# Final layer-norm statistics for the split gather/dense token tiles: initialising the statistics buffer

A Trainium2 kernel in Tile, reviewed for correctness before it was run.

## The reference

~~~python
import jax, jax.numpy as jnp
from jax import lax
import numpy as np
D_MODEL = 2048
BATCH = 1
SEQ = 512
DEPTH = 1
HEAD_DIM = 128
ROPE_THETA = 10000.0
BLOCK = 128
A_PATTERNS = ((128, 1), (512, 4), (2048, 16))
A_HEADS_PER_GROUP = 4
A_GROUPS = len(A_PATTERNS)
A_HEADS = A_HEADS_PER_GROUP * A_GROUPS
A_QKV = A_HEADS * HEAD_DIM
A_OUT = A_HEADS_PER_GROUP * HEAD_DIM
B_Q_HEADS = 8
B_KV_HEADS = 2
B_GROUP = B_Q_HEADS // B_KV_HEADS
B_WINDOW = 128
B_Q = B_Q_HEADS * HEAD_DIM
B_KV = B_KV_HEADS * HEAD_DIM
IN_COLS = 3 * A_QKV + B_Q + 2 * B_KV + 2 * D_MODEL
PEER_HEADS = 8
PEER_QDIM = 256
PEER_HALF = PEER_QDIM // 2
N_KEYS = 128
N_EXPERTS = N_KEYS * N_KEYS
PEER_TOPK = 16
PEER_CHUNK = 128
PLE_DIM = 256
LN_EPS = 1e-5
DN_ALPHA = (2 * DEPTH) ** 0.25
DN_BETA = (8 * DEPTH) ** -0.25
kernel_name = "hybrid_dilated_swa_peer_deepnorm"
def layer_norm(x, g, b):
    xf = x.astype(jnp.float32)
    mu = jnp.mean(xf, axis=-1, keepdims=True)
    var = jnp.mean(jnp.square(xf - mu), axis=-1, keepdims=True)
    return ((xf - mu) * lax.rsqrt(var + LN_EPS) * g.astype(jnp.float32) + b.astype(jnp.float32)).astype(x.dtype)
def rope_tables(seq):
    inv = 1.0 / (ROPE_THETA ** (jnp.arange(0, HEAD_DIM, 2, dtype=jnp.float32) / HEAD_DIM))
    ang = jnp.arange(seq, dtype=jnp.float32)[:, None] * inv[None, :]
    return jnp.cos(ang), jnp.sin(ang)
def apply_rope(t, cos, sin):
    t1, t2 = jnp.split(t.astype(jnp.float32), 2, axis=-1)
    c = cos[:, None, :]
    s = sin[:, None, :]
    return jnp.concatenate([t1 * c - t2 * s, t1 * s + t2 * c], axis=-1).astype(t.dtype)
def banded_causal_attention(q, k, v, max_dist, sink=None):
    L, hd = q.shape[-2], q.shape[-1]
    nb = -(-L // BLOCK)
    pad = nb * BLOCK - L
    if pad:
        q = jnp.pad(q, [(0, 0)] * (q.ndim - 2) + [(0, pad), (0, 0)])
        k = jnp.pad(k, [(0, 0)] * (k.ndim - 2) + [(0, pad), (0, 0)])
        v = jnp.pad(v, [(0, 0)] * (v.ndim - 2) + [(0, pad), (0, 0)])
    lead = k.shape[:-2]
    qb = q.reshape(*q.shape[:-2], nb, BLOCK, hd)
    def band(t):
        tb = t.reshape(*lead, nb, BLOCK, hd)
        prev = jnp.concatenate([jnp.zeros_like(tb[..., :1, :, :]), tb[..., :-1, :, :]], axis=-3)
        return jnp.concatenate([prev, tb], axis=-2)
    kb, vb = band(k), band(v)
    s = jnp.einsum('...gnqd,...nkd->...gnqk', qb, kb,
                   preferred_element_type=jnp.float32) * (hd ** -0.5)
    qpos = jnp.arange(nb)[:, None, None] * BLOCK + jnp.arange(BLOCK)[None, :, None]
    kpos = jnp.arange(nb)[:, None, None] * BLOCK - BLOCK + jnp.arange(2 * BLOCK)[None, None, :]
    dist = qpos - kpos
    mask = (dist >= 0) & (dist <= max_dist) & (kpos >= 0)
    s = jnp.where(mask, s, -jnp.inf)
    m = jnp.max(s, axis=-1)
    if sink is not None:
        m = jnp.maximum(m, sink)
    pr = jnp.exp(s - m[..., None])
    l = jnp.sum(pr, axis=-1)
    denom = l + jnp.exp(sink - m) if sink is not None else l
    o = jnp.einsum('...gnqk,...nkd->...gnqd', pr, vb.astype(jnp.float32)) / denom[..., None]
    o = o.reshape(*o.shape[:-3], nb * BLOCK, hd)[..., :L, :]
    m = m.reshape(*m.shape[:-2], nb * BLOCK)[..., :L]
    l = l.reshape(*l.shape[:-2], nb * BLOCK)[..., :L]
    return o, m, l
def dilated_group_attention(q, k, v, window, dil):
    Bn, H, S, hd = q.shape
    L = S // dil
    def gather(t):
        return t.reshape(Bn, H, L, dil, hd).transpose(0, 1, 3, 2, 4)
    o, m, l = banded_causal_attention(gather(q)[..., None, :, :], gather(k), gather(v), window // dil)
    o = o[..., 0, :, :].transpose(0, 1, 3, 2, 4).reshape(Bn, H, S, hd)
    m = m[..., 0, :].transpose(0, 1, 3, 2).reshape(Bn, H, S)
    l = l[..., 0, :].transpose(0, 1, 3, 2).reshape(Bn, H, S)
    return o, m, l
def hybrid_mixer(h, cos, sin, w_in, sinks, w_branch_a, w_branch_b, w_out):
    Bn, S, _ = h.shape
    z = h @ w_in
    cuts = [int(c) for c in np.cumsum([A_QKV, A_QKV, A_QKV, B_Q, B_KV, B_KV, D_MODEL])]
    qa, ka, va, qb, kb, vb, ga, gb = jnp.split(z, cuts, axis=-1)
    def heads_a(t):
        t = t.reshape(Bn, S, A_GROUPS, A_HEADS_PER_GROUP, HEAD_DIM)
        return t.transpose(2, 0, 3, 1, 4)
    qa = heads_a(apply_rope(qa.reshape(Bn, S, A_HEADS, HEAD_DIM), cos, sin))
    ka = heads_a(apply_rope(ka.reshape(Bn, S, A_HEADS, HEAD_DIM), cos, sin))
    va = heads_a(va)
    os_, ms_, ls_ = [], [], []
    for g, (window, dil) in enumerate(A_PATTERNS):
        o, m, l = dilated_group_attention(qa[g], ka[g], va[g], window, dil)
        os_.append(o)
        ms_.append(m)
        ls_.append(l)
    os_, ms_, ls_ = jnp.stack(os_), jnp.stack(ms_), jnp.stack(ls_)
    wts = ls_ * jnp.exp(ms_ - jnp.max(ms_, axis=0, keepdims=True))
    o_a = jnp.sum(wts[..., None] * os_, axis=0) / jnp.sum(wts, axis=0)[..., None]
    o_a = o_a.transpose(0, 2, 1, 3).reshape(Bn, S, A_OUT).astype(h.dtype)
    qb = apply_rope(qb.reshape(Bn, S, B_Q_HEADS, HEAD_DIM), cos, sin)
    qb = qb.reshape(Bn, S, B_KV_HEADS, B_GROUP, HEAD_DIM).transpose(0, 2, 3, 1, 4)
    kb = apply_rope(kb.reshape(Bn, S, B_KV_HEADS, HEAD_DIM), cos, sin).transpose(0, 2, 1, 3)
    vb = vb.reshape(Bn, S, B_KV_HEADS, HEAD_DIM).transpose(0, 2, 1, 3)
    sink = sinks.astype(jnp.float32).reshape(B_KV_HEADS, B_GROUP, 1, 1)
    o_b, _, _ = banded_causal_attention(qb, kb, vb, B_WINDOW - 1, sink)
    o_b = o_b.transpose(0, 3, 1, 2, 4).reshape(Bn, S, B_Q).astype(h.dtype)
    merged = jax.nn.sigmoid(ga) * (o_a @ w_branch_a) + jax.nn.sigmoid(gb) * (o_b @ w_branch_b)
    return merged @ w_out
def peer_ffn(h, wq, subkeys, u_tab, v_tab):
    Bn, S, D = h.shape
    T = Bn * S
    xt = h.reshape(T, D)
    q = (xt @ wq).reshape(T, PEER_HEADS, 2, PEER_HALF)
    s = jnp.einsum('thcd,hcnd->thcn', q, subkeys, preferred_element_type=jnp.float32)
    top_s, top_i = lax.top_k(s, PEER_TOPK)
    cand = top_s[:, :, 0, :, None] + top_s[:, :, 1, None, :]
    best_s, best_c = lax.top_k(cand.reshape(T, PEER_HEADS, PEER_TOPK * PEER_TOPK), PEER_TOPK)
    i1 = jnp.take_along_axis(top_i[:, :, 0], best_c // PEER_TOPK, axis=-1)
    i2 = jnp.take_along_axis(top_i[:, :, 1], best_c % PEER_TOPK, axis=-1)
    expert = i1 * N_KEYS + i2
    gate = jax.nn.softmax(best_s, axis=-1)
    nc = T // PEER_CHUNK
    def chunk(args):
        xc, ec, gc = args
        u = u_tab[ec]
        act = jax.nn.gelu(jnp.einsum('cd,chkd->chk', xc, u, preferred_element_type=jnp.float32),
                          approximate=False)
        w = (gc * act).astype(v_tab.dtype)
        return jnp.einsum('chk,chkd->cd', w, v_tab[ec])
    out = lax.map(chunk, (xt.reshape(nc, PEER_CHUNK, D),
                          expert.reshape(nc, PEER_CHUNK, PEER_HEADS, PEER_TOPK),
                          gate.reshape(nc, PEER_CHUNK, PEER_HEADS, PEER_TOPK)))
    return out.reshape(Bn, S, D).astype(h.dtype)
def setup_inputs(seed: int = 0) -> dict:
    key = jax.random.key(seed)
    ks = jax.random.split(key, 18)
    f = jnp.float32
    def nrm(k, shape, scale):
        return jax.random.normal(k, shape, f) * scale
    return {
        "x": nrm(ks[0], (BATCH, SEQ, D_MODEL), 1.0),
        "p": nrm(ks[1], (DEPTH, BATCH, SEQ, PLE_DIM), 1.0),
        "w_in": nrm(ks[2], (DEPTH, D_MODEL, IN_COLS), D_MODEL ** -0.5),
        "sinks": nrm(ks[3], (DEPTH, B_Q_HEADS), 0.5),
        "w_branch_a": nrm(ks[4], (DEPTH, A_OUT, D_MODEL), A_OUT ** -0.5),
        "w_branch_b": nrm(ks[5], (DEPTH, B_Q, D_MODEL), B_Q ** -0.5),
        "w_out": nrm(ks[6], (DEPTH, D_MODEL, D_MODEL), DN_BETA * D_MODEL ** -0.5),
        "ln1_g": 1.0 + nrm(ks[7], (DEPTH, D_MODEL), 0.02),
        "ln1_b": nrm(ks[8], (DEPTH, D_MODEL), 0.02),
        "peer_wq": nrm(ks[9], (DEPTH, D_MODEL, PEER_HEADS * PEER_QDIM), D_MODEL ** -0.5),
        "peer_subkeys": nrm(ks[10], (DEPTH, PEER_HEADS, 2, N_KEYS, PEER_HALF), PEER_HALF ** -0.5),
        "peer_u": nrm(ks[11], (DEPTH, N_EXPERTS, D_MODEL), D_MODEL ** -0.5),
        "peer_v": nrm(ks[12], (DEPTH, N_EXPERTS, D_MODEL), DN_BETA * PEER_HEADS ** -0.5),
        "ple_gate": nrm(ks[13], (DEPTH, D_MODEL, D_MODEL), D_MODEL ** -0.5),
        "ple_proj": nrm(ks[14], (DEPTH, PLE_DIM, D_MODEL), DN_BETA * PLE_DIM ** -0.5),
        "ln2_g": 1.0 + nrm(ks[15], (DEPTH, D_MODEL), 0.02),
        "ln2_b": nrm(ks[16], (DEPTH, D_MODEL), 0.02),
    }
def reference(x, p, w_in, sinks, w_branch_a, w_branch_b, w_out, ln1_g, ln1_b,
              peer_wq, peer_subkeys, peer_u, peer_v, ple_gate, ple_proj, ln2_g, ln2_b):
    cos, sin = rope_tables(x.shape[1])
    for i in range(DEPTH):
        mix = hybrid_mixer(x, cos, sin, w_in[i], sinks[i], w_branch_a[i], w_branch_b[i], w_out[i])
        h1 = layer_norm(DN_ALPHA * x + mix, ln1_g[i], ln1_b[i])
        ffn = peer_ffn(h1, peer_wq[i], peer_subkeys[i], peer_u[i], peer_v[i])
        ple = jax.nn.sigmoid(h1 @ ple_gate[i]) * (p[i] @ ple_proj[i])
        x = layer_norm(DN_ALPHA * h1 + ffn + ple, ln2_g[i], ln2_b[i])
    return x
_drawn_inputs = setup_inputs
def setup_inputs(seed=0):
    import zlib
    import numpy as np
    out = dict(_drawn_inputs(seed))
    spreads = {}
    factors = {'sinks': 8.0, 'ln2_g': 2.748, 'ln2_b': 2.901}
    for name, (base, spread) in spreads.items():
        noise = np.random.default_rng([zlib.crc32(name.encode()), seed]).standard_normal(out[name].shape)
        drawn = base * np.exp(spread * noise) if base else spread * noise
        out[name] = __import__('jax').numpy.asarray(drawn.astype(out[name].dtype))
    for name, factor in factors.items():
        out[name] = (out[name] * factor).astype(out[name].dtype)
    return out
~~~

## The kernel before

This version read memory that it had not written, or went out of bounds:

~~~text
RuntimeError: Attempt to read data for sbuf tensor st2_15212 (id: 2220) accessed memory that's potentially conflicting with
  - pj_hi_8939 (line 472, id: 1143)
~~~

Parts that the change does not touch are left out, as marked.

~~~python
import math
from contextlib import ExitStack
import concourse.bass as bass
import concourse.tile as tile
from concourse import mybir
from concourse.masks import make_identity
from concourse._compat import with_exitstack
F32 = mybir.dt.float32
F32R = mybir.dt.float32r
BF16 = mybir.dt.bfloat16
U32 = mybir.dt.uint32
AF = mybir.ActivationFunctionType
ALU = mybir.AluOpType
AX = mybir.AxisListType
PSUM = bass.MemoryType.PSUM
DRAM = bass.MemoryType.DRAM
P = 128
T = 512
D = 2048
KB = D // P
NT = T // P
GX = 64
T0 = P + GX
TD = T - T0
NB = TD // 16
HG = P + P * GX // P
SC = 128.0 ** -0.5
ALPHA = 2.0 ** 0.25
EPS = 1e-5
NEG = -3.0e38
GE = 8
HK = 128
# ... lines 33 to 59 left out
):
    nc = tc.nc
    gp = ctx.enter_context(tc.tile_pool(name="gp", bufs=1))
    wp = ctx.enter_context(tc.tile_pool(name="wp", bufs=3))
    pp = ctx.enter_context(tc.tile_pool(name="pp", bufs=8, space=PSUM))
    dp = ctx.enter_context(tc.tile_pool(name="dp", bufs=1, space=DRAM))
    ident = gp.tile([P, P], F32, name="ident")
# ... lines 67 to 69 left out
    def bank(name, dt=F32):
        return pp.tile([P, 512], dt, tag="ps", name=name)
    last_lo = [None]
    def load_split(src, name, n=1024, eng=None):
        raw = wp.tile([P, 1024], F32, tag="raw", name=f"raw_{name}")
        nc.sync.dma_start(raw[:, :n], src)
        hi = wp.tile([P, 1024], F32R, tag="whi", name=f"whi_{name}")
        lo = wp.tile([P, 1024], F32R, tag="wlo", name=f"wlo_{name}")
# ... lines 78 to 84 left out
    def slots(name):
        hi = gp.tile([P, KB, T], F32R, tag="slot_hi", name=f"{name}_hi")
        lo = gp.tile([P, KB, T], F32R, tag="slot_lo", name=f"{name}_lo")
# ... lines 88 to 103 left out
    for u in range(KB // 2):
        raw = wp.tile([P, 1024], F32, tag="raw", name=f"raw_x{u}")
# ... lines 106 to 119 left out
    op = s1.enter_context(tc.tile_pool(name="op", bufs=1))
    tp = s1.enter_context(tc.tile_pool(name="tp", bufs=17))
    sp = s1.enter_context(tc.tile_pool(name="sp", bufs=3))
    o_hi = op.tile([P, 12, T], F32R, name="o_hi")
    o_lo = op.tile([P, 12, T], F32R, name="o_lo")
    def t2k(name, dt=F32):
        return tp.tile([P, T], dt, tag="t2k", name=name)
    sa = ExitStack()
    ap_ = sa.enter_context(tc.tile_pool(name="ap", bufs=1))
    vp = sa.enter_context(tc.tile_pool(name="vp", bufs=2))
    rope_t = ap_.tile([P, 2, T], F32, name="rope_t")
    nc.sync.dma_start(rope_t, rope)
    mask_t = ap_.tile([P, 11 * P], F32, name="mask_t")
    nc.sync.dma_start(mask_t, masks)
    sink_t = ap_.tile([P, 8], F32, name="sink_t")
# ... lines 135 to 178 left out
    def a_v(j):
# ... lines 180 to 189 left out
        v = vp.tile([P, NT, 384], F32, tag="v", name=f"v{j}")
# ... lines 191 to 193 left out
    def a_scores(j, qk):
        m = sp.tile([P, 3, NT], F32, tag="m", name=f"m{j}")
# ... lines 196 to 215 left out
        nm = sp.tile([P, NT], F32, tag="nm", name=f"nm{j}")
# ... lines 217 to 219 left out
        l = sp.tile([P, 3, NT], F32, tag="l", name=f"l{j}")
# ... lines 221 to 227 left out
        f = sp.tile([P, NT], F32, tag="f", name=f"f{j}")
# ... lines 229 to 257 left out
    vb = vp.tile([P, NT, 384], F32, tag="v", name="vb")
# ... lines 259 to 270 left out
    def b_scores(h, q):
        c = h // 4
        k = kbs[c]
        m = sp.tile([P, NT], F32, tag="bm", name=f"bm{h}")
# ... lines 275 to 290 left out
        nm = sp.tile([P, NT], F32, tag="bnm", name=f"bnm{h}")
        nc.vector.tensor_scalar(nm, m, SC, sink_t[:, h:h + 1], op0=ALU.mult, op1=ALU.max)
        e = sp.tile([P, NT], F32, tag="be", name=f"be{h}")
        nc.scalar.activation(e, nm, AF.Exp, bias=sink_t[:, h:h + 1], scale=-1.0)
        nc.vector.tensor_scalar_mul(nm, nm, -1.0)
        l = sp.tile([P, NT], F32, tag="bl", name=f"bl{h}")
# ... lines 297 to 341 left out
    AHEAD = 2
# ... lines 343 to 345 left out
    mp = s1.enter_context(tc.tile_pool(name="mp", bufs=11))
    def branch(cb, g):
# ... lines 348 to 356 left out
        m = mp.tile([P, T], F32, tag="mg", name=f"mg{cb}") if cb < 11 else t2k(f"mg{cb}")
# ... lines 358 to 372 left out
    h1d = dp.tile([NT, P, D], F32, name="h1d")
    base = dp.tile([NT, P, D], F32, name="base")
    gd = dp.tile([P // GE, P, NB, GE * 16], F32, name="gd")
    lg = gp.tile([P, HG], F32, name="h1g_gate")
    eidx = gp.tile([P, HG], U32, name="eidx")
    act = gp.tile([P, HG], F32, name="act")
    hp = s2.enter_context(tc.tile_pool(name="hp", bufs=1))
    rp = s2.enter_context(tc.tile_pool(name="rp", bufs=2))
    s4 = ExitStack()
    kp = s4.enter_context(tc.tile_pool(name="kp", bufs=1))
    s3 = ExitStack()
    yp = s3.enter_context(tc.tile_pool(name="yp", bufs=1))
    xp = s3.enter_context(tc.tile_pool(name="xp", bufs=3))
    h1g = hp.tile([P, D], F32, tag="h1g", name="h1g")
    y = [h1g, hp.tile([P, D], F32, tag="h1x", name="y1"),
         yp.tile([P, D], F32, name="y2"), yp.tile([P, D], F32, name="y3")]
    lnc = yp.tile([P, 2, KB], F32, name="lnc")
    nc.scalar.dma_start(lnc, ln1c)
    lnb = yp.tile([P, 2, D], F32, name="lnb")
    nc.scalar.dma_start(lnb, ln1.partition_broadcast(P))
    st = yp.tile([P, NT, 4, 6], F32, name="st")
    mv = yp.tile([P, NT, 3], F32, name="mv")
# ... lines 395 to 403 left out
    def mix(half):
        tbs = (2 * half, 2 * half + 1)
        for c in range(4):
# ... lines 407 to 421 left out
            for tb in tbs:
                xr = xp.tile([P, 512], F32, tag="xr", name=f"xr{c}_{tb}")
# ... lines 424 to 426 left out
    def norm1(half):
# ... lines 428 to 438 left out
        for kb in range(KB):
# ... lines 440 to 443 left out
            t = xp.tile([P, 256], F32, tag="ht", name=f"ht{half}_{kb}")
# ... lines 445 to 467 left out
    h1x = hp.tile([P, D], F32, tag="h1x", name="h1x")
    for i in range(2):
        nc.scalar.dma_start(h1x[i * GX:(i + 1) * GX, :], h1d[1][0:GX, :])
    ep = s4.enter_context(tc.tile_pool(name="ep", bufs=2))
    pj_hi = ep.tile([P, 2, T], F32R, name="pj_hi", bufs=1)
    pj_lo = ep.tile([P, 2, T], F32R, name="pj_lo", bufs=1)
    sq = ExitStack()
    qp = sq.enter_context(tc.tile_pool(name="qp", bufs=2))
    k2 = sq.enter_context(tc.tile_pool(name="k2", bufs=2))
    raw = wp.tile([P, 1024], F32, tag="raw", name="raw_p")
# ... lines 478 to 481 left out
    io = kp.tile([P, P], F32, name="io")
    nc.scalar.dma_start(io, iota)
    tv = kp.tile([P, NT, 16, 16], F32, name="tv")
    ti = kp.tile([P, NT, 16, 16], U32, name="ti")
    ix = kp.tile([P, 2, NT, HK], F32, name="ix")
    bv = kp.tile([P, NT, 8, 16], F32, name="bv")
    bi = kp.tile([P, NT, 8, 16], U32, name="bi")
    def key_scores(half, hc, q):
        tbs = (2 * half, 2 * half + 1)
        sk = qp.tile([P, P], F32, tag="sk", name=f"sk{half}_{hc}")
        nc.scalar.dma_start(sk, subk[hc])
        pss = bank(f"pss{half}_{hc}")
        for i in range(2):
            c = slice(i * P, (i + 1) * P)
            nc.tensor.matmul(pss[:, c], q[:, c], sk, start=True, stop=True)
        s = qp.tile([P, 2 * P], F32, tag="s", name=f"s{half}_{hc}")
        nc.scalar.activation(s, pss[:, :2 * P], AF.Copy)
        for i, tb in enumerate(tbs):
            top16(nc, s[:, i * P:(i + 1) * P], tv[:, tb, hc, :], ti[:, tb, hc, :])
        if hc % 2:
            h = hc // 2
            for tb in tbs:
                cand = k2.tile([P, 16, 16], F32, tag="cand", name=f"cand{tb}_{h}")
                nc.vector.tensor_tensor(
                    cand, tv[:, tb, 2 * h, :].unsqueeze(2).to_broadcast([P, 16, 16]),
                    tv[:, tb, 2 * h + 1, :].unsqueeze(1).to_broadcast([P, 16, 16]), op=ALU.add)
                top16(nc, cand.rearrange("p a b -> p (a b)"), bv[:, tb, h, :], bi[:, tb, h, :])
        if hc % 4 == 3:
            for tb in tbs:
                lookup(tb, hc // 4)
    def lookup(tb, p):
        tf = k2.tile([P, 2, 2, 16], F32, tag="tf", name=f"tf{tb}_{p}")
        nc.vector.tensor_copy(tf.rearrange("p h c j -> p (h c) j"), ti[:, tb, 4 * p:4 * p + 4, :])
        bc = k2.tile([P, 2, 32], U32, tag="bc", name=f"bc{tb}_{p}")
        bif = bi[:, tb, 2 * p:2 * p + 2, :].rearrange("p h k -> p (h k)")
        nc.vector.tensor_single_scalar(bc[:, 0, :], bif, 4, op=ALU.logical_shift_right)
        nc.vector.tensor_single_scalar(bc[:, 1, :], bif, 15, op=ALU.bitwise_and)
        bcf = k2.tile([P, 2, 32], F32, tag="bcf", name=f"bcf{tb}_{p}")
        nc.vector.tensor_copy(bcf, bc)
        for half in range(2):
            oh = k2.tile([P, 2, 16, 16], F32, tag="oh", name=f"oh{tb}_{p}_{half}")
            o3 = oh.rearrange("p h k j -> p (h k) j")
            nc.vector.tensor_tensor(
                o3, bcf[:, half, :].unsqueeze(2).to_broadcast([P, 32, 16]),
                io[:, 0:16].unsqueeze(1).to_broadcast([P, 32, 16]), op=ALU.is_equal)
            nc.vector.tensor_tensor(oh, oh, tf[:, :, half, :].unsqueeze(2).to_broadcast([P, 2, 16, 16]),
                                    op=ALU.mult)
            nc.vector.tensor_reduce(out=ix[:, half, tb, 32 * p:32 * p + 32], in_=o3, op=ALU.add, axis=AX.X)
    def experts(tb):
        gt = kp.tile([P, HK], F32, name=f"gt{tb}") if tb else lg[:, 0:HK]
        g3 = gt.rearrange("p (h k) -> p h k", k=16)
        nc.vector.tensor_tensor(g3, bv[:, tb], bv[:, tb, :, 0:1].to_broadcast([P, 8, 16]), op=ALU.subtract)
        nc.scalar.activation(gt, gt, AF.Exp)
        den = k2.tile([P, 8], F32, tag="den", name=f"den{tb}")
        nc.vector.tensor_reduce(out=den, in_=g3, op=ALU.add, axis=AX.X)
        nc.vector.reciprocal(den, den)
        nc.vector.tensor_mul(g3, g3, den.unsqueeze(2).to_broadcast([P, 8, 16]))
        return ix[:, 0, tb, :], ix[:, 1, tb, :], gt
    state = {}
    def gather(k, table, name):
        row = rp.tile([P, D], F32, tag="row", name=name)
        nc.gpsimd.indirect_dma_start(out=row, out_offset=None, in_=table,
                                     in_offset=bass.IndirectOffsetOnAxis(ap=eidx[:, k:k + 1], axis=0))
        return row
    def gather_step(n):
        if n < HG:
            row = gather(n, u_rows, f"ur{n}")
            nc.vector.scalar_tensor_tensor(row, row, 1.0, h1g if n < HK else h1x, op0=ALU.mult, op1=ALU.mult,
                                           accum_out=act[:, n:n + 1])
            return
        if n == HG:
            nc.scalar.activation(act, act, AF.Gelu)
            nc.vector.tensor_mul(act, act, lg)
            a0 = hp.tile([P, D], F32, tag="h1g", name="accg")
            nc.gpsimd.dma_start(a0, base[0])
            ax = hp.tile([P, D], F32, tag="h1x", name="accx")
            nc.gpsimd.memset(ax[GX:P, :], 0.0)
            nc.gpsimd.dma_start(ax[0:GX, :], base[1][0:GX, :])
            state["acc"] = (a0, ax)
        k = n - HG
        row = gather(k, v_rows, f"vr{k}")
        o = state["acc"][k >= HK]
        nc.vector.scalar_tensor_tensor(o, row, act[:, k:k + 1], o, op0=ALU.mult, op1=ALU.add)
    steps = [0, 0]
    def gather_to(n):
        while steps[1] < min(n, 2 * HG):
            with tc.issue_after(last_lo[0].ins):
                gather_step(steps[1])
            steps[1] += 1
    picks = {}
    def half_keys(half, early):
        prev = None
        for hc in range(16):
            ps = column_block(w_q[hc], hs, f"wq{half}_{hc}",
                              eng=nc.gpsimd if hc >= 3 or half else None,
                              pre=pre_q if not half and hc == 0 else (),
                              ts=slice(half * 2 * P, (half + 1) * 2 * P))
            q = qp.tile([P, 2 * P], F32, tag="q", name=f"q{half}_{hc}")
            nc.scalar.activation(q, ps[:, :2 * P], AF.Copy)
            if prev is not None:
                key_scores(half, *prev)
            prev = (hc, q)
            if early:
                gather_to(steps[1] + early)
        if half:
            fill(2)
        key_scores(half, *prev)
        for tb in (2 * half, 2 * half + 1):
            picks[tb] = experts(tb)
    gdw = gd.rearrange("g p b i -> p g b i")
    def dense_gates(tb):
        i1, i2, gt = picks[tb]
        ps = bank(f"pit{tb}")
        for i, a in enumerate((i1, i2, gt)):
            nc.tensor.transpose(ps[:, i * P:(i + 1) * P], a, ident)
        tt = k3.tile([P, 3, P], F32, tag="tt", name=f"tt{tb}", bufs=2)
        nc.vector.tensor_copy(tt, ps[:, 0:384].rearrange("p (a t) -> p a t", t=P))
        for b in range(GX // 16 if tb == 1 else 0, 8):
            fill(1 if (tb * 8 + b) % 4 else 0)
            if (tb * 8 + b) % 2:
                gather_to(steps[1] + 3)
            sg = k3.tile([P, P, 16], F32, tag="sg", name=f"sg{tb}_{b}", bufs=2)
            for t4 in range(4):
                ps = bank(f"pg{tb}_{b}_{t4}")
                t0 = b * 16 + t4 * 4
                o1 = k3.tile([P, 4, P], F32, tag="o1", name=f"o1_{tb}_{t0}", bufs=4)
                for t1 in range(4):
                    eng = nc.gpsimd if t1 % 2 else nc.vector
                    eng.tensor_scalar(o1[:, t1, :], io, tt[:, 0, t0 + t1:t0 + t1 + 1], None, op0=ALU.is_equal)
                on_act = t4 % 2 == 0
                if on_act:
                    eq = k3.tile([P, 4, P], F32, tag="eq", name=f"eq{tb}_{t0}", bufs=2)
                    nc.vector.tensor_tensor(
                        eq, tt[:, 1, t0:t0 + 4].unsqueeze(2).to_broadcast([P, 4, P]),
                        io.unsqueeze(1).to_broadcast([P, 4, P]), op=ALU.is_equal)
                for t1 in range(4):
                    t = t0 + t1
                    o2 = k3.tile([P, P], F32, tag="o2", name=f"o2_{tb}_{t}", bufs=8)
                    if on_act:
                        nc.scalar.activation(o2, eq[:, t1, :], AF.Copy, scale=tt[:, 2, t:t + 1])
                    else:
                        nc.vector.tensor_scalar(o2, io, tt[:, 1, t:t + 1], tt[:, 2, t:t + 1],
                                                op0=ALU.is_equal, op1=ALU.mult)
                    nc.tensor.matmul(ps[:, t1 * P:(t1 + 1) * P], o1[:, t1, :], o2, start=True, stop=True)
                nc.scalar.activation(sg[:, :, t4 * 4:(t4 + 1) * 4].rearrange("p i t -> p t i"),
                                     ps.rearrange("p (t i) -> p t i", i=P), AF.Copy)
            nc.sync.dma_start(gdw[:, :, tb * 8 + b - T0 // 16, :], sg.rearrange("p (g i) t -> p g (i t)", i=GE))
    def ple_units():
        for c in range(4):
            cs = slice(c * 512, (c + 1) * 512)
            ps = [bank(f"pg{c}_{tb}") for tb in range(NT)]
            for u in range(KB // 2):
                hi, lo = load_split(w_gate[c][:, u * 1024:(u + 1) * 1024], f"pg{c}_{u}", eng=nc.gpsimd)
                for k in range(2):
                    kb = 2 * u + k
                    s = slice(k * 512, (k + 1) * 512)
                    for tb in range(NT):
                        ts = slice(tb * P, (tb + 1) * P)
                        mm3(ps[tb], hs[0][:, kb, ts], hs[1][:, kb, ts], hi[:, s], lo[:, s],
                            kb == 0, kb == KB - 1)
                if u < KB // 2 - 1:
                    yield
            phi, plo = load_split(w_proj[c], f"pj{c}")
            for tb in range(NT):
                ts = slice(tb * P, (tb + 1) * P)
                pj = bank(f"pj{c}_{tb}")
                for k in range(2):
                    s = slice(k * 512, (k + 1) * 512)
                    mm3(pj, pj_hi[:, k, ts], pj_lo[:, k, ts], phi[:, s], plo[:, s], k == 0, k == 1)
                hr = ep.tile([P, 512], F32, tag="hr", name=f"hr{c}_{tb}")
                nc.sync.dma_start(hr, h1d[tb][:, cs])
                sg = ep.tile([P, 512], F32, tag="psg", name=f"psg{c}_{tb}")
                nc.scalar.activation(sg, ps[tb], AF.Sigmoid)
                nc.vector.tensor_mul(sg, pj, sg)
                nc.vector.scalar_tensor_tensor(sg, hr, ALPHA, sg, op0=ALU.mult, op1=ALU.add)
                nc.gpsimd.dma_start(base[tb][:, cs], sg)
            yield
    units = ple_units()
    def fill(n):
        for _ in range(n):
            next(units, None)
    half_keys(0, 0)
    ef = k2.tile([P, 2, HK], F32, tag="ef", name="ef", bufs=1)
    for tb in range(2):
        nc.vector.scalar_tensor_tensor(ef[:, tb, :], picks[tb][0], 128.0, picks[tb][1], op0=ALU.mult, op1=ALU.add)
    nc.vector.tensor_copy(eidx[:, 0:HK], ef[:, 0, :])
    for i in range(P // GX):
        ps_, ks = slice(i * GX, (i + 1) * GX), slice(i * GX, (i + 1) * GX)
        nc.vector.tensor_copy(eidx[ps_, HK:HG], ef[0:GX, 1, ks])
        nc.vector.tensor_copy(lg[ps_, HK:HG], picks[1][2][0:GX, ks])
    half_keys(1, 2)
    sq.close()
    k3 = s4.enter_context(tc.tile_pool(name="k3", bufs=3))
    for tb in range(1, NT):
        dense_gates(tb)
    fill(32)
    s4.close()
    accp = s2.enter_context(tc.tile_pool(name="accp", bufs=1))
    acc = accp.tile([P, KB, TD], F32, name="acc")
    s5 = ExitStack()
    ap2 = s5.enter_context(tc.tile_pool(name="ap2", bufs=2))
    NG = P // GE
    calls = [0, steps[1]]
    def gather_steps():
        calls[0] += 1
        gather_to(calls[1] + calls[0] * (2 * HG - calls[1]) // (NG * 16 - 16))
    lng = None
    st2 = accp.tile([P, NT + 1, 4, 6], F32, name="st2")
    mv2 = accp.tile([P, NT + 1, 3], F32, name="mv2")
    z = {}
    span = {1: (GX, P), 2: (0, P), 3: (0, P)}
    def stats2(lo, hi):
        for tb in range(lo, hi):
            nc.vector.bn_aggr(mv2[:, tb, 0:2], st2[:, tb, :, :].rearrange("p a b -> p (a b)"))
        v = mv2[:, lo:hi, 1]
        nc.vector.tensor_scalar_add(v, v, EPS)
        nc.scalar.activation(v, v, AF.Sqrt)
        nc.vector.reciprocal(v, v)
        return nc.vector.scalar_tensor_tensor(mv2[:, lo:hi, 2], mv2[:, lo:hi, 0], -1.0, v,
                                              op0=ALU.mult, op1=ALU.mult)
    def finish(zt, st, dst, c, n, shared):
        cs = slice(c, c + n)
        o = zt[:, cs]
        k = o.shape[0]
        if shared:
            nc.scalar.activation(o, o, AF.Identity, bias=mv2[:k, st, 2:3], scale=mv2[:k, st, 1:2])
            nc.vector.tensor_mul(o, o, lng[:k, 0, cs])
            nc.gpsimd.tensor_add(o, o, lng[:k, 1, cs])
        else:
            nc.vector.scalar_tensor_tensor(o, o, mv2[:k, st, 0:1], lng[:k, 0, cs],
                                           op0=ALU.subtract, op1=ALU.mult)
            nc.vector.scalar_tensor_tensor(o, o, mv2[:k, st, 1:2], lng[:k, 1, cs],
                                           op0=ALU.mult, op1=ALU.add)
        nc.sync.dma_start(dst[:, cs], o)
    for g in range(NG):
        a_hi, a_lo = [], []
        for e in range(GE):
            i2 = g * GE + e
            if e == 0:
                gt = ap2.tile([P, NB, GE, 16], F32, tag="gt", name=f"gl{i2}", bufs=1)
                nc.scalar.dma_start(gt.rearrange("p b i t -> p b (i t)"), gd[g])
            ps = bank(f"hp{i2}")
            for u in range(2):
                hi, lo = load_split(u_dense[i2][:, u * 1024:(u + 1) * 1024], f"u{i2}_{u}")
                for k in range(8):
                    kb = u * 8 + k
                    s = slice(k * P, (k + 1) * P)
                    mm3(ps[:, :TD], hi[:, s], lo[:, s], hs[0][:, kb, T0:T], hs[1][:, kb, T0:T],
                        kb == 0, kb == KB - 1)
            a = ap2.tile([P, TD], F32, tag="a", name=f"a{i2}")
            nc.scalar.activation(a, ps[:, :TD], AF.Gelu)
            a3 = a.rearrange("p (b t) -> p b t", t=16)
            nc.vector.tensor_mul(a3, a3, gt[:, :, e, :])
            h = ap2.tile([P, TD], F32R, tag="ah", name=f"ah{i2}", bufs=GE + 2)
            l = ap2.tile([P, TD], F32R, tag="al", name=f"al{i2}", bufs=GE + 2)
            nc.scalar.activation(h, a, AF.Copy)
            nc.vector.tensor_sub(l, a, h)
            a_hi.append(h)
            a_lo.append(l)
            gather_steps()
        if g == NG - 1:
            lng = gp.tile([P, 2, D], F32, tag="slot_lo", name="lng")
            nc.sync.dma_start(lng, ln2.partition_broadcast(P))
            zs = gp.tile([P, NT - 1, D], F32, tag="slot_hi", name="zs")
            for tb in range(1, NT):
                lo_, hi_ = span[tb]
                z[tb] = zs[0:hi_ - lo_, tb - 1, :]
                nc.sync.dma_start(z[tb], base[tb][lo_:hi_, :])
        for c in range(8):
            ws = []
            for u in range(GE // 4):
                ws.append(load_split(v_dense[(g * 8 + c) * 2 + u], f"vd{g}_{c}_{u}"))
            for b in range(2):
                db = c * 2 + b
                ps = bank(f"vp{g}_{db}")
                for e in range(GE):
                    hi, lo = ws[e // 4]
                    o = (e % 4) * 256 + b * P
                    s = slice(o, o + P)
                    mm3(ps[:, :TD], hi[:, s], lo[:, s], a_hi[e], a_lo[e], e == 0, e == GE - 1)
                if g == 0:
                    nc.vector.tensor_copy(acc[:, db, :], ps[:, :TD])
                else:
                    nc.vector.tensor_add(acc[:, db, :], acc[:, db, :], ps[:, :TD])
            if g == NG - 1 and c % 2:
                for tb in range(1, NT):
                    ps = bank(f"zt{tb}_{c}")
                    lo_, hi_ = span[tb]
                    k = hi_ - lo_
                    for i in range(4):
                        nc.tensor.transpose(ps[:k, i * P:(i + 1) * P],
                                            acc[:, 2 * c - 2 + i, tb * P + lo_ - T0:tb * P + hi_ - T0], ident)
                    cs = slice(c // 2 * 512, c // 2 * 512 + 512)
                    nc.vector.tensor_add(z[tb][:, cs], z[tb][:, cs], ps[:k, :])
                    nc.vector.bn_stats(st2[:k, tb, c // 2, :], z[tb][:, cs])
            gather_steps()
        if g == NG - 1:
            a0, ax = state["acc"]
            up = rp.tile([P, D], F32, tag="row", name="up")
            nc.sync.dma_start(up[0:GX, :], ax[GX:P, :])
            nc.vector.tensor_add(ax[0:GX, :], ax[0:GX, :], up[0:GX, :])
            for st, zt, dst in ((0, a0, out_rows[0]), (NT, ax[0:GX, :], out_rows[1][0:GX, :])):
                for c in range(4):
                    nc.vector.bn_stats(st2[:zt.shape[0], st, c, :], zt[:, c * 512:(c + 1) * 512])
                stats2(st, st + 1)
                finish(zt, st, dst, 0, D, False)
    ready = stats2(1, NT)
    with tc.issue_after(ready.ins):
        for n in (0, 1024):
            for tb in range(1, NT):
                for c in (0, 512):
                    lo_, hi_ = span[tb]
                    finish(z[tb], tb, out_rows[tb][lo_:hi_, :], n + c, 512, c == 0)
    s5.close()
    s2.close()
def top16(nc, a, vals, idx):
    nc.vector.max(vals[:, 0:8], a)
    nc.vector.max_index(idx[:, 0:8], vals[:, 0:8], a)
    nc.vector.match_replace(a, vals[:, 0:8], a, NEG)
    nc.vector.max(vals[:, 8:16], a)
    nc.vector.max_index(idx[:, 8:16], vals[:, 8:16], a)
def _layout(inp):
    import numpy as np
    c = np.ascontiguousarray
    g = {k: np.asarray(v) for k, v in inp.items()}
    x = g["x"][0]
    n = np.arange(T)
    perm = (n % P) * NT + n // P
    a = {}
    def moving(m):
        k = m.shape[0] // P
        return c(m.reshape(k, P, m.shape[1]).transpose(1, 0, 2).reshape(P, -1))
    def blocks(m, cols):
        k = m.shape[0] // P
        b = m.shape[1] // cols
        return c(m.reshape(k, P, b, cols).transpose(2, 1, 0, 3).reshape(b, P, k * cols))
    a["xT"] = moving(c(x[perm].T))
    a["x"] = c(x)
    a["pT"] = moving(c(g["p"][0, 0][perm].T))
    w = g["w_in"][0]
    order = []
    for j in range(4):
        for h in range(3):
            order += [(h * 4 + j) * P, 1536 + (h * 4 + j) * P]
    kb, vb, qb = 3 * 1536 + 1024, 3 * 1536 + 1280, 3 * 1536
    order += [kb, kb + P, vb, vb + P] + [qb + h * P for h in range(8)]
    ga = 3 * 1536 + 1536
    for b in range(KB):
        order += [ga + b * P, ga + D + b * P]
    wb = w.reshape(KB, P, -1, P)
    a["w_z"] = c(wb[:, :, [o // P for o in order], :].transpose(2, 1, 0, 3).reshape(len(order), P, D))
    va = w[:, 3072:4608].reshape(D, 3, 4, P).transpose(0, 2, 1, 3).reshape(D, 1536)
    a["w_v"] = blocks(va, 384)
    inv = (1.0 / (np.float32(10000.0) ** (np.arange(0, P, 2, dtype=np.float32) / np.float32(P)))).astype(np.float32)
    ang = perm.astype(np.float32)[None, :] * inv[:, None]
    cos, sin = np.cos(ang).astype(np.float32), np.sin(ang).astype(np.float32)
    a["rope"] = c(np.stack([np.concatenate([cos, cos]), np.concatenate([sin, -sin])], 1))
    q = np.arange(P)[:, None]
    k = np.arange(P)[None, :]
    off = np.float32(-1e30)
    ms = []
    for i in range(7):
        d = 4 * (q - k) - (i - 3)
        ms.append((d >= 0) & (d <= 128))
    ms.append(k <= q)
    ms.append((k <= q) & ((q - k) % 4 == 0))
    pos = (np.arange(P) % 32) * 4 + np.arange(P) // 32
    pq, pk = pos[:, None], pos[None, :]
    ms.append(pk > pq)
    ms.append(pk <= pq)
    a["masks"] = c(np.concatenate([np.where(m, np.float32(0), off) for m in ms], 1).astype(np.float32))
    a["sinks"] = c(g["sinks"][0])
    a["w_br"] = blocks(np.concatenate([g["w_branch_a"][0], g["w_branch_b"][0]], 0), P)
    a["w_out"] = blocks(g["w_out"][0], 512)
    ln1 = np.stack([g["ln1_g"][0], g["ln1_b"][0]])
    a["ln1c"] = c(ln1.reshape(2, KB, P).transpose(2, 0, 1))
    a["ln1"] = c(ln1)
    a["w_q"] = blocks(g["peer_wq"][0], P)
    a["subk"] = c(g["peer_subkeys"][0].reshape(16, P, P).transpose(0, 2, 1))
    a["iota"] = c(np.broadcast_to(np.arange(P, dtype=np.float32), (P, P)))
    u = g["peer_u"][0]
    a["u_dense"] = c(u.reshape(P, P, KB, P).transpose(1, 3, 2, 0).reshape(P, P, D))
    a["u_rows"] = c(u)
    v = g["peer_v"][0]
    a["v_dense"] = c(v.reshape(P, P // GE, 2, 4, 8, 256).transpose(1, 4, 2, 0, 3, 5).reshape(-1, P, 1024))
    a["v_rows"] = c(v)
    a["w_gate"] = blocks(g["ple_gate"][0], 512)
    a["w_proj"] = blocks(g["ple_proj"][0], 512)
    a["ln2"] = c(np.stack([g["ln2_g"][0], g["ln2_b"][0]]))
    return a
_INS = ["xT", "x", "pT", "w_z", "w_v", "rope", "masks", "sinks", "w_br", "w_out", "ln1c", "ln1", "w_q", "subk",
        "iota", "u_dense", "u_rows", "v_dense", "v_rows", "w_gate", "w_proj", "ln2"]
def kernel(**inputs):
    import numpy as np
    import concourse.bacc as bacc
    from concourse.bass_utils import run_bass_kernel_spmd
    a = _layout(inputs)
    nc = bacc.Bacc("TRN2", target_bir_lowering=False, num_devices=1)
    arrays, args = {}, []
    for name in _INS:
        arrays[f"in_{name}"] = a[name]
        args.append(nc.dram_tensor(f"in_{name}", a[name].shape, mybir.dt.from_np(a[name].dtype),
                                   kind="ExternalInput").ap())
    args.append(nc.dram_tensor("out_0", (T, D), F32, kind="ExternalOutput").ap())
    with tile.TileContext(nc, schedule_with_timeline_sim=True) as tc:
        hybrid_layer(tc, *args)
    r = run_bass_kernel_spmd(nc, [arrays], core_ids=[0])
    return r.results[0]["out_0"].reshape(1, T, D)
~~~

## The change

The tail of the kernel normalises five row groups: tile 0 and the first 64 rows of tile 1 from the gather path, and the last 64 rows of tile 1 plus tiles 2 and 3 from the dense path. Two of the groups fill only 64 partitions of `st2`, while `stats2` aggregates all 128. The change zeroes the whole of `st2` right after it is allocated, so every later `bn_aggr` reads bytes that this tile has written. Rows that hold no token carry zero statistics, and `finish` never uses them.

~~~diff
--- before.py
+++ after.py
@@ -687,8 +687,9 @@
         gather_to(calls[1] + calls[0] * (2 * HG - calls[1]) // (NG * 16 - 16))
     lng = None
     st2 = accp.tile([P, NT + 1, 4, 6], F32, name="st2")
     mv2 = accp.tile([P, NT + 1, 3], F32, name="mv2")
+    nc.vector.memset(st2, 0.0)
     z = {}
     span = {1: (GX, P), 2: (0, P), 3: (0, P)}
     def stats2(lo, hi):
         for tb in range(lo, hi):
~~~

## The check

The check is the build for the chip, then a run in the instruction-level simulator with its race detector on. The run must end, and the outputs must be finite and agree with the reference within bounds. The ways it can end:

A. it passes
B. a data race: two accesses to the same memory (SBUF, PSUM or DRAM) that nothing orders, a PSUM bank conflict among them
C. a semaphore race: a wait that different increments can meet, or an increment or clear that is not ordered with a wait and can change what the wait sees
D. deadlock or hang: instructions wait on each other for ever, whether the build finds the cycle, the simulator stops, or the run times out
E. NaN or inf turns up in an output or on the way
F. wrong values: finite, but they differ from the reference by more than the check allows
G. a read of memory that was never written or still holds another tile's data, or an access out of bounds
H. the build refuses the kernel: no space, an operand or instruction that the hardware rules do not allow, or a check of the builder such as low-precision accumulation
I. the chip stops the program with an error

## The review, before the run

**What failed before.** `span[1] = (GX, P)` gives k = 64, so `bn_stats(st2[:k, tb, c // 2, :], ...)` writes only partitions 0..63 of slot 1. The `ax[0:GX, :]` pass writes only partitions 0..63 of slot NT = 4. `stats2` then reads `st2[:, tb, :, :]` on 128 partitions, so 64..127 still belonged to `pj_hi`. The memset covers [128, 5, 4, 6], so that read is now of owned bytes.

**Ordering of the new write.** `accp` opens after `s4.close()`. The memset is the first write of `st2`, so it waits for the release of the `ep` and `kp` tiles beneath it. Nothing earlier in program order depends on it, so it closes no cycle. The later `bn_stats` writes run on the same engine, and Tile tracks both the write-after-write and the read-after-write. Safe. `st2` has its own tag with one buffer and is never rotated.

**Other partial tiles.**
- `mv2`: `bn_aggr` writes columns 0:2 on all partitions and the last op of `stats2` writes column 2. Safe.
- `ax`: rows 64..127 come from the memset and rows 0..63 from `base[1][0:GX, :]`. Safe.
- `up`: rows 0..63 are written and only those are read. Safe.
- `lg`, `eidx`: columns 0..127 are filled whole; 128..191 by two 64-partition copies. Safe.
- `h1x`: both halves are loaded. Safe.

**Counts.** HG = 192, so there are 384 gather steps. 32 run in `half_keys(1, 2)` and 30 in `dense_gates` (2 + 4 + 4 odd blocks, three each), so 62 precede the dense loop. `fill(32)` completes `base` before step 192 loads it. The divisor is 240 and the loop makes 256 calls, so the gathers end before the last group needs `state["acc"]`.

**Indices.** T0 = 192, TD = 320, NB = 20. `tb * 8 + b - T0 // 16` runs 0..19. The tile 1 slice of `acc` is columns 0..63. `z[1]`, `base[1][64:128]` and `out_rows[1][64:128]` agree. `u_dense` and `v_dense` match their use in `mm3`.

**Least trust: `bn_aggr` on zero statistics.** Each `bn_stats` result of six values is two triples of count, mean and count-scaled variance, and the aggregate divides by the summed count. In slots 1 and 4, partitions 64..127 now hold eight triples with count 0. The total count is 0, so mean and variance are 0/0, which is NaN unless the instruction's model guards an empty count.

`v + EPS` does not repair a NaN. It passes on through `Sqrt`, `reciprocal` and the product into `mv2[64:128, 1, :]` and `mv2[64:128, 4, :]`.

These values cannot reach the output. `finish` takes `mv2[:k, st, ...]` with k = 64 for both groups, so a check on outputs alone would stay clean. A check that each instruction's values are finite would stop at `bn_aggr` or at the add or Sqrt that follows. The kernel uses finite sentinels throughout (`NEG = -3.0e38`, a mask of -1e30), which fits a run that does not tolerate non-finite intermediates. Zero is the wrong filler for a count. Narrowing `stats2` to the live rows, or seeding a positive count, would remove the doubt.

If the model guards an empty count, the variance is 0, `v` becomes sqrt(1e-5) and its reciprocal is about 316. Everything is then finite and no other fault was found.

**Numerics.** Both branches of `finish` compute (o − mean)·rstd·g + b. The live rows of `st2` are fully overwritten by four 512-wide `bn_stats`, so the zeros do not bias them.

Chances: A 0.41, B 0.02, C 0.01, D 0.01, E 0.48, F 0.03, G 0.02, H 0.01, I 0.01.

Forecast: E.

## The result

The version produced NaN or inf.

~~~text
NonfiniteError: mv2_15213 has 64 nan elements, 50%
~~~

## The repair

A later version passed the same check. Against the failing version:

~~~diff
--- before.py
+++ after.py
@@ -682,24 +682,26 @@
     ap2 = s5.enter_context(tc.tile_pool(name="ap2", bufs=2))
     NG = P // GE
     calls = [0, steps[1]]
     def gather_steps():
         calls[0] += 1
         gather_to(calls[1] + calls[0] * (2 * HG - calls[1]) // (NG * 16 - 16))
     lng = None
     st2 = accp.tile([P, NT + 1, 4, 6], F32, name="st2")
     mv2 = accp.tile([P, NT + 1, 3], F32, name="mv2")
-    nc.vector.memset(st2, 0.0)
+    nc.vector.memset(mv2, 1.0)
+    used = {0: P, 1: P - GX, 2: P, 3: P, 4: GX}
     z = {}
     span = {1: (GX, P), 2: (0, P), 3: (0, P)}
     def stats2(lo, hi):
         for tb in range(lo, hi):
-            nc.vector.bn_aggr(mv2[:, tb, 0:2], st2[:, tb, :, :].rearrange("p a b -> p (a b)"))
+            k = used[tb]
+            nc.vector.bn_aggr(mv2[:k, tb, 0:2], st2[:k, tb, :, :].rearrange("p a b -> p (a b)"))
         v = mv2[:, lo:hi, 1]
         nc.vector.tensor_scalar_add(v, v, EPS)
         nc.scalar.activation(v, v, AF.Sqrt)
         nc.vector.reciprocal(v, v)
         return nc.vector.scalar_tensor_tensor(mv2[:, lo:hi, 2], mv2[:, lo:hi, 0], -1.0, v,
                                               op0=ALU.mult, op1=ALU.mult)
     def finish(zt, st, dst, c, n, shared):
         cs = slice(c, c + n)
         o = zt[:, cs]
~~~

## Which parts matter

Each of these was run through the same check:

- only the part of the repair at lines 691 to 691 (from `nc.vector.memset(st2, 0.0)`) of the failing version: read memory that it had not written, or went out of bounds ("RuntimeError: Attempt to read data for sbuf tensor st2_15212 (id: 2220) accessed memory that's potentially conflicting with /   - pj_hi_8939 (line 472, id: 1143)")

## Why

**The lines.** `nc.vector.memset(st2, 0.0)` puts zeros into partitions of `st2` that no token ever fills. `stats2` then aggregates them with the rest:

`nc.vector.bn_aggr(mv2[:, tb, 0:2], st2[:, tb, :, :].rearrange("p a b -> p (a b)"))`

Two of the five slots are half empty. Slot 1 belongs to rows `span[1] = (GX, P)`, so its `bn_stats(st2[:k, tb, c // 2, :], ...)` writes k = 64 partitions. Slot 4 (`NT`) belongs to `ax[0:GX, :]`, and `bn_stats(st2[:zt.shape[0], st, c, :], ...)` again writes 64. Partitions 64 to 127 of both slots hold only the zeros of the memset.

**From zeros to the message.** An aggregate of statistics whose counts are all zero has a total count of zero, so it divides zero by zero. That is inferred, since the inside of `bn_aggr` is not shown. It fits the report, which counts exactly 64 NaN elements in `mv2`, the size of one empty half.

The "50%" narrows the place. It means 128 elements were looked at, one per partition.
- `stats2(0, 1)` aggregates a slot with all 128 rows live, so it gives no NaN.
- `stats2(st, st + 1)` with st = 4 makes `v = mv2[:, lo:hi, 1]` a view of 128 elements, 64 of them empty rows. This matches.
- `stats2(1, NT)` would make `v` 384 elements with 64 bad ones, about 17%.
- The two columns that one `bn_aggr` writes are 256 elements. With both columns NaN the count would be 128, and with one it would be 25%.

So the report fits an operand on slot 4 with one value per partition: `v` in the add, the `Sqrt` or the reciprocal, or column 0 or 2 in the last operation. Which of these raised it is not settled.

**The repair.** The narrowing of the aggregate, `k = used[tb]` with `mv2[:k, tb, 0:2]` and `st2[:k, tb, :, :]`, is the cure. Empty partitions of `st2` are no longer read, so they need no filler. With it, `nc.vector.memset(st2, 0.0)` can go.

`nc.vector.memset(mv2, 1.0)` belongs to the same cure. The operations after the aggregate still cover all 128 partitions through `mv2[:, lo:hi, 1]` and `mv2[:, lo:hi, 0]`. The empty rows now hold 1.0, which stays finite through the add, the square root and the reciprocal. Without that memset these rows would be read unwritten (not run).

The dictionary `used` gives 64 for slots 1 and 4 and 128 for the others, the same row counts that the `bn_stats` calls write. No line of the repair is unrelated.

**What the run of a part shows.** The hunk at line 691 alone swaps the two memsets and adds `used`, but leaves `bn_aggr` at full height. It brings back the read of `st2` against `pj_hi`. With the memset of `st2` gone, initialising `mv2` does not suffice, and this repair needs its narrowed `bn_aggr`. The narrowed `bn_aggr` with the old memset of `st2` kept was not run.

**Cure or silence.** The repair takes the empty rows out of the aggregation, so the cause is gone. The filler 1.0 in `mv2` keeps unused lanes written and finite. `finish` takes `mv2[:k, ...]`, so neither filler reaches an output.

## On a chip

Probably only the checker objects: `finish` reads `mv2[:k, ...]` with k = 64 for both half-filled groups, so the NaN rows do not reach an output. The Trainium skill, VectorE: DVE Perf Modes, says that each partition is its own pipeline with no path across lanes, so a bad lane does not spoil a live one in the Vector operations. What the chip's own aggregation returns for a zero count is not shown.

## The review in hindsight

The review was right. The deciding step was following the zeros past the read that they were meant to satisfy: "The total count is 0, so mean and variance are 0/0, which is NaN unless the instruction's model guards an empty count." It also proposed narrowing `stats2` to the live rows, which the repair does for `bn_aggr`.

Two points were weaker. The layout of the six statistics was stated as fact although nothing shown gives it. Slots 1 and 4 were treated alike, while the code order pointed to slot 4 first: `stats2(st, st + 1)` stands before `ready = stats2(1, NT)`. A prediction that both aggregate columns are NaN would have shown up as 128 of 256 elements had the `bn_aggr` output been what was reported; the message shows 64 at 50%. The other suggested remedy, a positive seed count, was not run.

Leaving 0.41 on a pass was a hedge over whether the model guards an empty count and whether intermediates are checked. The argument from finite sentinels such as `NEG` was indirect, but it pointed the right way; outcome E, "in an output or on the way", already covers intermediates.

## What to carry to other kernels

When a memset is added to satisfy a read of unwritten memory, follow the filler through every instruction that consumes it; zero can be a bad value where it acts as a count or a divisor. It is better to narrow the reader to the partitions that were written, as `bn_aggr` was narrowed here. Then check the operations after it that still run at full height and give their idle rows a value that stays finite. Idle lanes that no output uses can still stop a run that checks intermediates for NaN.
